# Two transformer layers: window and differential attention, convolutional gated feed-forward

A Trainium2 kernel in Tile, and a series of changes to it. Each change is traced through the code, then its result is given.

The kernel keeps the transposed activations in `x_sb` and runs two layers of normalisation, two kinds of attention, output projection and a gated feed-forward block. Most large products are made by `mm3`, which multiplies F32R high and low parts in three matmuls that accumulate in one PSUM bank. All weights but the first two units stream through `emit_unit`: a DMA from the sync queue fills a `wr` tile, the Scalar engine makes the high part, and the Vector or GPSIMD engine makes the low part. `next_unit` emits these units up to `AHEAD` units before use and hands them out by index. Python generators, woven by `weave`, set the code order of attention and projections, while Tile derives semaphores and slot releases from the reads and writes of each tile.

## The inputs

The reference program's inputs, by name, type and shape:

~~~text
x: float32 [1, 512, 1024]
g_attn: float32 [2, 1024]
w_in: float32 [2, 1024, 2304]
qn_a: float32 [2, 64]
kn_a: float32 [2, 64]
sink: float32 [2, 8]
qn_b: float32 [2, 64]
kn_b: float32 [2, 64]
lq1: float32 [2, 64]
lk1: float32 [2, 64]
lq2: float32 [2, 64]
lk2: float32 [2, 64]
subln: float32 [2, 128]
w_out: float32 [2, 1024, 1024]
g_ffn: float32 [2, 1024]
w_up: float32 [2, 1024, 5632]
conv_w: float32 [2, 3, 2816]
conv_b: float32 [2, 2816]
w_down: float32 [2, 2816, 1024]
~~~

## The kernel

This version passes the check below.

~~~python
import math
from contextlib import ExitStack
import numpy as np
import concourse.bass as bass
import concourse.tile as tile
from concourse import mybir
from concourse._compat import with_exitstack
F32 = mybir.dt.float32
F32R = mybir.dt.float32r
AF = mybir.ActivationFunctionType
ALU = mybir.AluOpType
AX = mybir.AxisListType.X
P = 128
S = 512
D = 1024
NK = D // P
NT = S // P
DEPTH = 2
HD = 64
D_FF = 2816
NF = D_FF // P
EPS = 1e-6
NEG = -1e30
FF_PARTS = ((0, 12), (12, 22))
CHUNKS = ("akv", "aq0", "aq1", "bv0", "bq0", "bk0", "bv1", "bq1", "bk1")
CW = 256
ATT = 92.0
AHEAD = 3
LAG = 2
RP = 4
SMP = 12
EARLY_IN = 4
FIRST_MM = 1
N_COL = NK + NK + 3 * NF + NF + 1
N_ROW = 4 * HD + 8 + 4 * HD
@with_exitstack
def kernel_body(
    ctx: ExitStack,
    tc: tile.TileContext,
    xT: bass.AP,
    w_in: bass.AP,
    w_out0: bass.AP,
    w_out1: bass.AP,
    w_up: bass.AP,
    w_down: tuple,
    col_par: bass.AP,
    row_par: bass.AP,
    rope: bass.AP,
    mask: bass.AP,
    ident_in: bass.AP,
    out: bass.AP,
    depth: int = DEPTH,
):
    nc = tc.nc
    PSUM = bass.MemoryType.PSUM
    const = ctx.enter_context(tc.tile_pool(name="const", bufs=1))
    sb = ctx.enter_context(tc.tile_pool(name="sb", bufs=1))
    ps = ctx.enter_context(tc.tile_pool(name="ps", bufs=1, space=PSUM))
    def pair(name):
        return sb.tile([P, 2, S], F32R, tag="pair", bufs=8, name=name)
    def keep(name):
        return sb.tile([P, 2, S], F32R, tag="keep", bufs=10, name=name)
    def hid(name, part):
        return sb.tile([P, S], F32R, tag=f"hid{part}", bufs=NK, name=name)
    def prob(name):
        return sb.tile([P, 2, S], F32R, tag="prob", bufs=4, name=name)
    def tmp(name, n=S):
        return sb.tile([P, S + 16], F32, tag="tmp", bufs=8, name=name)[:, :n]
    def rp(name):
        return sb.tile([P, 2, CW], F32, tag="rp", bufs=RP, name=name)
    def small(name, n):
        return sb.tile([P, n], F32, tag="small", bufs=28, name=name)
    def smp(name, n):
        return sb.tile([P, n], F32, tag="smp", bufs=SMP, name=name)
    def mm(name):
        return ps.tile([P, S], F32, tag="mm", bufs=2, name=name)
    def at(name):
        return ps.tile([P, S], F32, tag="at", bufs=2, name=name)
    def sc2(name):
        return ps.tile([P, 2, S], F32, tag="sc", bufs=1, name=name)
    def accum(name):
        return ps.tile([P, S], F32, tag="acc", bufs=1, name=name)
    def tq(name):
        return ps.tile([P, S], F32, tag="tq", bufs=1, name=name)
    cyc = {"i": 0}
    def wide(name):
        cyc["i"] += 1
        i = cyc["i"] % 5
        return sc2(name)[:, 0] if i == 4 else (mm, at)[i % 2](name)
    def turn(name):
        cyc["i"] += 1
        return (mm, at)[cyc["i"] % 2](name)
    def run(gen):
        for _ in gen:
            pass
    def chain(*gens):
        for g in gens:
            yield from g
    def weave(*tracks):
        live = [[g, total, 0.0, None] for g, total in tracks]
        while live:
            free = [v for v in live if v[3] is None or v[3]()]
            tr = min(free, key=lambda v: v[2] / v[1])
            try:
                step = next(tr[0])
                tr[3] = step if callable(step) else None
                if tr[3] is None:
                    tr[2] += step
            except StopIteration:
                live.remove(tr)
    x_sb = [const.tile([P, S], F32, name=f"x{k}") for k in range(NK)]
    x_v = xT.rearrange("(k p) s -> p k s", p=P)
    out_v = out.rearrange("(k p) s -> p k s", p=P)
    ident = const.tile([P, P], F32, name="ident")
    cols = const.tile([P, DEPTH, N_COL + 7], F32, name="cols")
    rope_sb = const.tile([P, 2, NT, HD], F32, name="rope_sb")
    mask_sb = const.tile([P, 3 * P], F32, name="mask_sb")
    unit = const.tile([P, 16], F32, name="unit")
    ones, nhalf, warm, gate, zero = (unit[:, i:i + 1] for i in range(5))
    nc.gpsimd.memset(ones, 1.0)
    nc.gpsimd.memset(nhalf, -0.5)
    nc.gpsimd.memset(zero, 0.0)
    c0 = NK
    c1 = c0 + NK
    c2 = c1 + 3 * NF
    c3 = c2 + NF
    units = []
    for l in range(depth):
        for c in range(len(CHUNKS)):
            for u in range(2):
                units.append((w_in[l, c, u], (4, CW), "in" if c < EARLY_IN else "inb"))
        for d in range(4):
            units.append((w_out0[l, d], (8, P), "out"))
        for p in range(2):
            for d in range(2):
                units.append((w_out1[l, p, d], (8, P), "out"))
        for pi, (f0, f1) in enumerate(FF_PARTS):
            for f in range(f0, f1):
                for j in range(2):
                    units.append((w_up[l, f, j], (NK, P), "up"))
            for d in range(NK):
                for u in range(2):
                    units.append((w_down[pi][l, d, u], ((f1 - f0) // 2, P), "down"))
    state = {"emitted": 0, "used": 0}
    ready = []
    def emit_unit():
        i = state["emitted"]
        src, (k, n), kind = units[i]
        raw = sb.tile([P, k, n], F32, tag="wr", bufs=2, name=f"wr{i}")
        hi = sb.tile([P, k, n], F32R, tag="wh", bufs=3, name=f"wh{i}")
        lo = sb.tile([P, k, n], F32R, tag="wl", bufs=3, name=f"wl{i}")
        nc.sync.dma_start(raw, src)
        eng = nc.gpsimd if kind in ("inb", "out") else nc.vector
        split(eng, hi, lo, raw)
        ready.append((hi, lo))
        state["emitted"] += 1
    def split(eng, hi, lo, raw):
        nc.scalar.copy(hi, raw)
        eng.tensor_tensor(out=lo, in0=raw, in1=hi, op=ALU.subtract)
    def next_unit():
        while state["emitted"] < min(len(units), state["used"] + 1 + AHEAD):
            emit_unit()
        u = ready[state["used"]]
        state["used"] += 1
        return u
    def mm3(acc, a, b, start, stop):
        nc.tensor.matmul(acc, lhsT=a[0], rhs=b[0], start=start, stop=False)
        nc.tensor.matmul(acc, lhsT=a[0], rhs=b[1], start=False, stop=False)
        nc.tensor.matmul(acc, lhsT=a[1], rhs=b[0], start=False, stop=stop)
    class Norm:
        def __init__(self, l, base, name):
            self.l, self.base, self.name = l, base, name
            self.x = []
            self.hi = [None] * NK
            self.lo = [None] * NK
            self.first = l == 0 and base == 0
            self.part = sb.tile([P, S], F32, tag="tab", bufs=3, name=f"{name}_sum")
        def add(self, k, x):
            g = cols[:, self.l, self.base + k:self.base + k + 1]
            self.hi[k] = hid(f"{self.name}_h{k}", 0)
            self.lo[k] = hid(f"{self.name}_l{k}", 1)
            nc.scalar.activation(self.hi[k], x, AF.Copy, scale=g)
            nc.vector.scalar_tensor_tensor(out=self.lo[k], in0=x, scalar=g, in1=self.hi[k],
                                           op0=ALU.mult, op1=ALU.subtract)
            self.x.append(x)
        def square(self, k):
            sq = self.part if k == 0 else tmp(f"{self.name}_q{k}")
            nc.scalar.activation(sq, self.x[k], AF.Square, **({"scale": gate} if self.first else {}))
            if k:
                eng = nc.vector if self.first else nc.gpsimd
                eng.tensor_tensor(out=self.part, in0=self.part, in1=sq, op=ALU.add)
        def rms(self):
            acc = accum(f"{self.name}_ss")
            for t in range(NT):
                nc.tensor.matmul(acc[:, t:t + 1], lhsT=self.part[:, t * P:(t + 1) * P], rhs=ones,
                                 start=True, stop=True)
            v = small(f"{self.name}_v", NT)
            nc.vector.tensor_scalar(out=v, in0=acc[:, 0:NT], scalar1=1.0 / D, scalar2=EPS,
                                    op0=ALU.mult, op1=ALU.add)
            r = small(f"{self.name}_r", NT)
            rsqrt(r, v)
            return r
    def rsqrt(o, i):
        e = nhalf if len(i.shape) == 2 else nhalf.unsqueeze(2)
        nc.gpsimd.tensor_tensor(out=o, in0=i, in1=e.broadcast_to(list(i.shape)), op=ALU.pow)
    def split_out(hi, lo, src):
        split(nc.vector, hi, lo, src)
    nc.scalar.activation(warm, ones, AF.Copy, scale=ones)
    nc.sync.dma_start(cols[:, :, :N_COL], col_par)
    first_w = [[sb.tile([P, 4, CW], dt, tag=tag, bufs=b, name=f"{tag}_f{i}")
                for dt, tag, b in ((F32, "prob", 4), (F32R, "wh", 3), (F32R, "wl", 3))] for i in range(2)]
    for k in range(NK):
        nc.sync.dma_start(x_sb[k], x_v[:, k])
        nc.sync.dma_start(first_w[k // 4][0][:, k % 4], units[k // 4][0][:, k % 4])
    state.update(emitted=2, used=2)
    ready.extend([None, None])
    nc.sync.dma_start(ident, ident_in)
    norm = Norm(0, 0, "na0")
    first_banks = []
    for tp in range(2):
        b = mm(f"pj0_akv_{tp}")
        nc.tensor.matmul(b, lhsT=zero.broadcast_to([P, P]), rhs=zero.broadcast_to([P, S]), start=True, stop=False)
        first_banks += [b[:, i * CW:(i + 1) * CW] for i in range(2)]
    for k in range(NK):
        norm.add(k, x_sb[k])
        raw, hi, lo = (v[:, k % 4] for v in first_w[k // 4])
        split(nc.vector, hi, lo, raw)
        for t in range(NT):
            mm3(first_banks[t], (norm.hi[k][:, t * P:(t + 1) * P], norm.lo[k][:, t * P:(t + 1) * P]),
                (hi, lo), False, k == NK - 1 and t % 2 == 1)
    emit_unit()
    emit_unit()
    nc.vector.tensor_scalar(out=gate, in0=ready[-1][1][:, 0, :1], scalar1=1.0, scalar2=1.0, op0=ALU.max, op1=ALU.min)
    nc.sync.dma_start(rope_sb, rope)
    nc.sync.dma_start(mask_sb, mask)
    for k in range(NK):
        norm.square(k)
    for l in range(depth):
        lam_init = 0.8 - 0.6 * math.exp(-0.3 * l)
        rows = sb.tile([P, N_ROW + 8], F32, tag="rows", bufs=1, name=f"rows{l}")[:, :N_ROW]
        nc.sync.dma_start(rows, row_par[l:l + 1, :].partition_broadcast(P))
        tabs = [None] * 4
        def make_tabs(which):
            for i in which:
                tabs[i] = sb.tile([P, 2, NT, HD], F32, tag="tab", bufs=3, name=f"tab{l}_{i}")
                g = rows[:, i * HD:(i + 1) * HD]
                nc.gpsimd.tensor_tensor(out=tabs[i][:, 0], in0=rope_sb[:, 0],
                                  in1=g.unsqueeze(1).broadcast_to([P, NT, HD]), op=ALU.mult)
                for h in range(2):
                    gs = rows[:, i * HD + 32 * (1 - h):i * HD + 32 * (1 - h) + 32]
                    nc.gpsimd.tensor_tensor(out=tabs[i][:, 1, :, 32 * h:32 * h + 32],
                                      in0=rope_sb[:, 1, :, 32 * h:32 * h + 32],
                                      in1=gs.unsqueeze(1).broadcast_to([P, NT, 32]), op=ALU.mult)
        make_tabs((1, 0))
        if l:
            make_tabs((2, 3))
        sink = rows[:, 256:264]
        nsink = sb.tile([P, 8], F32, tag="nsink", bufs=2, name=f"nsink{l}")
        nc.vector.tensor_scalar(out=nsink, in0=sink, scalar1=-1.0, scalar2=None, op0=ALU.mult)
        lv = rows[:, 264:264 + 256].rearrange("p (a b d) -> p a b d", a=2, b=2)
        lprod = tmp(f"lprod{l}")[:, :2 * HD]
        lp = lprod.rearrange("p (a d) -> p a d", a=2)
        nc.vector.tensor_tensor(out=lp, in0=lv[:, :, 0], in1=lv[:, :, 1], op=ALU.mult)
        ldot = small(f"ldot{l}", 2)
        nc.vector.tensor_reduce(out=ldot, in_=lp, axis=AX, op=ALU.add)
        lexp = small(f"lexp{l}", 2)
        nc.scalar.activation(lexp, ldot, AF.Exp)
        nlam = sb.tile([P, 1], F32, tag="nlam", bufs=2, name=f"nlam{l}")
        nc.vector.tensor_scalar(out=nlam, in0=lexp[:, 1:2], scalar1=lexp[:, 0:1], scalar2=lam_init,
                                op0=ALU.subtract, op1=ALU.subtract)
        if l:
            r_tok = norm.rms()
        h_in = norm
        def project(name, done, alloc):
            w = [next_unit(), next_unit()]
            for tp in range(NT // 2):
                bank = alloc(f"pj{l}_{name}_{tp}").rearrange("p (t c) -> p t c", t=2)
                bank = [bank[:, i] for i in range(2)]
                for i in range(2):
                    t = 2 * tp + i
                    for k in range(NK):
                        mm3(bank[i], (h_in.hi[k][:, t * P:(t + 1) * P], h_in.lo[k][:, t * P:(t + 1) * P]),
                            (w[k // 4][0][:, k % 4, :], w[k // 4][1][:, k % 4, :]), k == 0, k == NK - 1)
                        if k % 4 == 3:
                            if i and k == NK - 1:
                                done(bank, tp)
                            yield 1.3
        def scaled(name, bank, tp):
            raw = rp(name)
            for i in range(2):
                nc.scalar.activation(raw[:, i], bank[i], AF.Copy, scale=r_tok[:, 2 * tp + i:2 * tp + i + 1])
            return raw
        def qk_out(raw, tp, tab, dst, nm, rq):
            n = raw.shape[2]
            nh = n // HD
            nm = f"{nm}{l}_{tp}"
            t2 = slice(2 * tp, 2 * tp + 2)
            sq = rp(f"sq_{nm}")[:, :, :n]
            nc.scalar.activation(sq, raw, AF.Square)
            heads = lambda v: v.rearrange("p t (h d) -> p t h d", d=HD)
            ss = smp(f"ss_{nm}", 2 * nh).rearrange("p (t h) -> p t h", t=2)
            nc.vector.tensor_reduce(out=ss, in_=heads(sq), axis=AX, op=ALU.add)
            sv = smp(f"sv_{nm}", 2 * nh).rearrange("p (t h) -> p t h", t=2)
            if rq is None:
                nc.vector.tensor_scalar(out=sv, in0=ss, scalar1=1.0 / HD, scalar2=EPS, op0=ALU.mult, op1=ALU.add)
                rs = smp(f"rs_{nm}", 2 * nh).rearrange("p (t h) -> p t h", t=2)
            else:
                nc.vector.tensor_scalar(out=sv, in0=ss, scalar1=EPS * HD, scalar2=None, op0=ALU.add)
                rs = rq
            rsqrt(rs, sv)
            tb = sq
            for i in range(2):
                sv_ = tab[:, 1, 2 * tp + i].rearrange("p (two d) -> p two d", two=2).unsqueeze(1).broadcast_to([P, nh, 2, 32])
                (nc.vector if nm[1] == "a" else nc.gpsimd).tensor_tensor(
                    out=tb[:, i].rearrange("p (h two d) -> p h two d", two=2, d=32),
                    in0=raw[:, i].rearrange("p (h two d) -> p h two d", two=2, d=32)[:, :, ::-1, :],
                    in1=sv_, op=ALU.mult)
            cv = tab[:, 0, t2].unsqueeze(2).broadcast_to([P, 2, nh, HD])
            nc.gpsimd.tensor_tensor(out=heads(raw), in0=heads(raw), in1=cv, op=ALU.mult)
            nc.gpsimd.tensor_tensor(out=raw, in0=raw, in1=tb, op=ALU.add)
            if rq is None:
                nc.vector.tensor_tensor(out=heads(raw), in0=heads(raw), in1=rs.unsqueeze(3).broadcast_to([P, 2, nh, HD]),
                                        op=ALU.mult)
            nb = n // P
            tr = tq(f"tr_{nm}")[:, :nb * CW].rearrange("p (b q) -> p b q", b=nb)
            for b in range(nb):
                for i in range(2):
                    nc.tensor.transpose(tr[:, b, i * P:(i + 1) * P], raw[:, i, b * P:(b + 1) * P], ident)
            o = slice(tp * CW, (tp + 1) * CW)
            split_out(dst[0][:, :, o], dst[1][:, :, o], tr)
        def v_out(src, hi, lo, t):
            nc.scalar.activation(hi, src, AF.Copy, scale=r_tok[:, t:t + 1])
            nc.vector.scalar_tensor_tensor(out=lo, in0=src, scalar=r_tok[:, t:t + 1], in1=hi,
                                           op0=ALU.mult, op1=ALU.subtract)
        ka_t, va_t = keep(f"ka{l}"), keep(f"va{l}")
        ka = (ka_t[:, 0], ka_t[:, 1])
        va = (va_t[:, 0], va_t[:, 1])
        def akv_done(bank, tp):
            raw = scaled(f"raw_kv{l}_{tp}", bank, tp)
            split_out(*(v[:, tp * CW:(tp + 1) * CW].rearrange("p (t d) -> p t d", t=2) for v in va), raw[:, :, P:])
            qk_out(raw[:, :, :P], tp, tabs[1], [v.unsqueeze(1) for v in ka], "ka", None)
        if l:
            run(project("akv", akv_done, turn))
        rqa = sb.tile([P, NT, 4, 2], F32, tag="rqa", bufs=1, name=f"rqa{l}")
        rqb = sb.tile([P, NT, 4, 2], F32, tag="rqb", bufs=1, name=f"rqb{l}")
        qa = [(pair(f"qah{l}_{i}"), pair(f"qal{l}_{i}")) for i in range(2)]
        def proj_a(i, alloc):
            yield from project(f"aq{i}", lambda bank, tp: qk_out(
                scaled(f"raw_qa{i}{l}_{tp}", bank, tp), tp, tabs[0], qa[i], f"qa{i}",
                rqa[:, 2 * tp:2 * tp + 2, 2 * i:2 * i + 2, :].rearrange("p t a b -> p t (a b)")), alloc)
        qk = {}
        if l:
            run(proj_a(0, turn))
        else:
            p0 = proj_a(0, at)
            for _ in range(FIRST_MM):
                next(p0)
            r_tok = norm.rms()
            for tp in range(2):
                akv_done(first_banks[2 * tp:2 * tp + 2], tp)
                next(p0)
            make_tabs((2, 3))
            run(p0)
        run(proj_a(1, turn if l else lambda nm: (lambda n: sc2(n)[:, 0], turn)[int(nm[-1])](nm)))
        y_hi = [None] * 8
        y_lo = [None] * 8
        ya = [(keep(f"yh{l}_{i}"), keep(f"yl{l}_{i}")) for i in range(2)]
        for i in range(4):
            y_hi[i], y_lo[i] = ya[i // 2][0][:, i % 2], ya[i // 2][1][:, i % 2]
        def a_scores(ip, qb):
            kb0, kb1 = max(qb - 1, 0), min(qb + 2, NT)
            n = (kb1 - kb0) * P
            m0 = (kb0 - qb + 1) * P
            nm = f"a{l}_{ip}_{qb}"
            q, k = qa[ip], ka
            mx = small(f"mx_{nm}", 4)
            so = []
            for i in range(2):
                scp = sc2(f"sc_{nm}_{i}")
                sc = (scp[:, 0], scp[:, 1])
                for j, (u, v) in enumerate(((0, 0), (0, 1), (1, 0))):
                    for g in range(2):
                        rs = slice(g * HD, (g + 1) * HD)
                        nc.tensor.matmul(sc[g][:, :n], lhsT=q[u][rs, i, qb * P:(qb + 1) * P],
                                         rhs=k[v][rs, kb0 * P:kb1 * P], start=j == 0, stop=j == 2)
                for g in range(2):
                    s = tmp(f"so_{nm}_{i}_{g}")
                    nc.vector.tensor_tensor_reduce(out=s[:, :n], in0=sc[g][:, :n], in1=mask_sb[:, m0:m0 + n],
                                                   op0=ALU.add, op1=ALU.max, scale=1.0, scalar=-3.0e38,
                                                   accum_out=mx[:, 2 * i + g:2 * i + g + 1])
                    so.append(s)
                yield 1.0
            by_g = lambda v: v.rearrange("p (g i) -> p i g", g=2)[:, 2 * ip:2 * ip + 2, :]
            pairs = lambda v: v.rearrange("p (i g) -> p i g", g=2)
            rq = rqa[:, qb, 2 * ip:2 * ip + 2, :]
            ngm = small(f"ng_{nm}", 4)
            nc.vector.tensor_tensor(out=pairs(mx), in0=pairs(mx), in1=rq, op=ALU.mult)
            nc.vector.scalar_tensor_tensor(out=pairs(ngm), in0=pairs(mx), scalar=-1.0, in1=by_g(nsink),
                                           op0=ALU.mult, op1=ALU.min)
            dn = small(f"dn_{nm}", 4)
            nc.vector.tensor_tensor(out=pairs(dn), in0=pairs(ngm), in1=by_g(sink), op=ALU.add)
            es = small(f"es_{nm}", 4)
            nc.scalar.activation(es, dn, AF.Exp)
            ls = small(f"ls_{nm}", 4)
            for i in range(4):
                nc.scalar.activation(so[i][:, :n], so[i][:, :n], AF.Exp, bias=ngm[:, i:i + 1],
                                     scale=rqa[:, qb, 2 * ip + i // 2, i % 2:i % 2 + 1],
                                     accum_out=ls[:, i:i + 1])
            nc.vector.tensor_tensor(out=ls, in0=ls, in1=es, op=ALU.add)
            rl = small(f"rl_{nm}", 4)
            nc.vector.reciprocal(rl, ls)
            for i in range(4):
                nc.vector.tensor_scalar(out=so[i][:, :n], in0=so[i][:, :n], scalar1=rl[:, i:i + 1], scalar2=None,
                                        op0=ALU.mult)
            a_so[ip, qb] = so
        def a_values(ip, qb):
            kb0, kb1 = max(qb - 1, 0), min(qb + 2, NT)
            nkb = kb1 - kb0
            nm = f"a{l}_{ip}_{qb}"
            so = a_so.pop((ip, qb))
            pv = accum(f"pv_{nm}")
            pb = []
            for b in range(nkb):
                tr = at(f"pt_{nm}_{b}")
                for g in range(2):
                    for i in range(2):
                        o = (2 * g + i) * P
                        nc.tensor.transpose(tr[:, o:o + P], so[2 * i + g][:, b * P:(b + 1) * P], ident)
                pt = prob(f"p_{nm}_{b}")
                split_out(pt[:, 0], pt[:, 1], tr)
                pb.append((pt[:, 0], pt[:, 1]))
                yield 0.5
            for b in range(nkb):
                kb = kb0 + b
                mm3(pv, (va[0][:, kb * P:(kb + 1) * P], va[1][:, kb * P:(kb + 1) * P]), pb[b],
                    b == 0, b == nkb - 1)
                yield 0.65
            for g in range(2):
                rs = slice(g * HD, (g + 1) * HD)
                o = slice(qb * P, (qb + 1) * P)
                split_out(ya[ip][0][rs, :, o], ya[ip][1][rs, :, o],
                          pv[rs, g * 2 * P:(g + 1) * 2 * P].rearrange("p (a q) -> p a q", q=P))
        a_so = {}
        vb = {}
        def bv_done(half, bank, tp):
            v = keep(f"vb{l}_{half}_{tp}")
            vb[half, tp] = (v[:, 0], v[:, 1])
            for i in range(2):
                o = slice(i * CW, (i + 1) * CW)
                v_out(bank[i], v[:, 0, o], v[:, 1, o], 2 * tp + i)
        b_st = {}
        def b_scores(half, qb, j):
            h = 2 * half + j
            qp, i = qb // 2, 2 * j + qb % 2
            if i == 0:
                b_st[half, qp] = small(f"bl{l}_{half}_{qp}", 8)
            lsum = b_st[half, qp][:, 2 * i:2 * i + 2]
            nm = f"b{l}_{h}_{qb}"
            mx = small(f"mx_{nm}", 2)
            rq = rqb[:, qb, h, :]
            q, k = qk[half]
            e = []
            scp = sc2(f"sc_{nm}")
            sc = (scp[:, 0], scp[:, 1])
            for i, (u, v) in enumerate(((0, 0), (0, 1), (1, 0))):
                for c in range(2):
                    rs = slice(c * HD, (c + 1) * HD)
                    nc.tensor.matmul(sc[c], lhsT=q[u][rs, j, qb * P:(qb + 1) * P], rhs=k[v][rs, j, :],
                                     start=i == 0, stop=i == 2)
            nc.vector.tensor_reduce(out=mx, in_=scp, axis=AX, op=ALU.max)
            nc.vector.scalar_tensor_tensor(out=mx, in0=mx, scalar=-1.0, in1=rq, op0=ALU.mult, op1=ALU.mult)
            for c in range(2):
                e.append(tmp(f"e_{nm}_{c}"))
                nc.scalar.activation(e[c], sc[c], AF.Exp, bias=mx[:, c:c + 1], scale=rq[:, c:c + 1],
                                     accum_out=lsum[:, c:c + 1])
                yield 0.65
            rl = small(f"rl_{nm}", 1)
            nc.vector.reciprocal(rl, lsum[:, 1:2])
            al = small(f"al_{nm}", 1)
            nc.vector.tensor_scalar(out=al, in0=lsum[:, 0:1], scalar1=rl, scalar2=nlam,
                                    op0=ALU.mult, op1=ALU.mult)
            nc.vector.scalar_tensor_tensor(out=e[0], in0=e[1], scalar=al, in1=e[0], op0=ALU.mult, op1=ALU.add)
            b_st[half, qb, j] = e[0]
        def b_weights(half, qb, j):
            h = 2 * half + j
            w = b_st.pop((half, qb, j))
            if qb % 2 == 0:
                b_st[half, j, "w"] = [prob(f"w{n}_b{l}_{h}_{qb}").rearrange("p a (b q) -> p (a b) q", b=2)
                                      for n in "hl"]
            wt = b_st[half, j, "w"]
            tr = (mm if half and j else at)(f"wt_b{l}_{h}_{qb}")
            for b in range(NT):
                nc.tensor.transpose(tr[:, b * P:(b + 1) * P], w[:, b * P:(b + 1) * P], ident)
            o = slice(qb % 2 * P, qb % 2 * P + P)
            split_out(wt[0][:, :, o], wt[1][:, :, o], tr.rearrange("p (b q) -> p b q", b=NT))
            yield 0.5
        def b_values(half, qp, j):
            if j == 0:
                b_st[half, qp, "acc"] = accum(f"yb{l}_{half}_{qp}")
            yb = b_st[half, qp, "acc"][:, j * CW:(j + 1) * CW]
            wt = b_st.pop((half, j, "w"))
            for b in range(NT):
                vh, vl = (v[:, b % 2 * CW + j * P:b % 2 * CW + j * P + P] for v in vb[half, b // 2])
                mm3(yb, (vh, vl), (wt[0][:, b], wt[1][:, b]), b == 0, b == NT - 1)
                if b % 2:
                    yield 0.7
        def b_norm(half, qp):
            nm = f"yb{l}_{half}_{qp}"
            yb = b_st.pop((half, qp, "acc"))
            y = tmp(f"y_{nm}")
            nc.scalar.activation(y, yb, AF.Copy, scale=cols[:, l, c3:c3 + 1])
            sq = tmp(f"sq_{nm}")
            nc.scalar.activation(sq, yb, AF.Square)
            le = small(f"le_{nm}", 4)
            lsum = b_st.pop((half, qp)).rearrange("p (i c) -> p i c", c=2)[:, :, 0]
            nc.vector.scalar_tensor_tensor(out=le, in0=lsum, scalar=EPS / (1.0 - lam_init) ** 2, in1=lsum,
                                           op0=ALU.mult, op1=ALU.mult)
            yield 0.2
            ss = tq(f"ss_{nm}")
            for i in range(4):
                nc.tensor.matmul(ss[:, i:i + 1], lhsT=sq[:, i * P:(i + 1) * P], rhs=ones, start=True, stop=True)
            rr = small(f"rr_{nm}", 4)
            nc.vector.scalar_tensor_tensor(out=rr, in0=ss[:, :4], scalar=1.0 / (P * (1.0 - lam_init) ** 2), in1=le,
                                           op0=ALU.mult, op1=ALU.add)
            rsqrt(rr, rr)
            yield 0.5
            rt = tq(f"rt_{nm}")
            for i in range(4):
                nc.tensor.matmul(rt[:, i * P:(i + 1) * P], lhsT=rr[:, i:i + 1].broadcast_to([P, P]), rhs=ident,
                                 start=True, stop=True)
            nc.vector.tensor_tensor(out=y, in0=y, in1=rt, op=ALU.mult)
            if qp == 0:
                yh, yl = keep(f"yh{l}_b{half}"), keep(f"yl{l}_b{half}")
                b_st[half, "y"] = (yh, yl)
                for j in range(2):
                    y_hi[4 + 2 * half + j], y_lo[4 + 2 * half + j] = yh[:, j], yl[:, j]
            yh, yl = (v[:, :, qp * CW:(qp + 1) * CW] for v in b_st[half, "y"])
            split_out(yh, yl, y.rearrange("p (j q) -> p j q", j=2))
            b_st["yb", half, qp] = True
            yield 0.5
        def attend():
            seq = [("a", qb, ip) for ip in range(2) for qb in range(NT)]
            seq += [(half, 2 * qp + i, j) for half in range(2) for qp in range(2) for j in range(2) for i in range(2)]
            waiting, norms = [], []
            def values():
                kind, qb, j = waiting.pop(0)
                if kind == "a":
                    yield from a_values(j, qb)
                    if (qb, j) == (NT - 1, 1):
                        b_st["ya"] = True
                    return
                yield from b_weights(kind, qb, j)
                if norms:
                    yield from norms.pop(0)
                if qb % 2:
                    yield from b_values(kind, qb // 2, j)
                    if j:
                        g = b_norm(kind, qb // 2)
                        yield next(g)
                        norms.append(g)
            for kind, qb, j in seq:
                if kind == "a":
                    yield from a_scores(j, qb)
                else:
                    if (qb, j) == (0, 0):
                        yield lambda: ("done", kind) in qk
                    yield from b_scores(kind, qb, j)
                waiting.append((kind, qb, j))
                while len(waiting) > (1 if kind == "a" else LAG):
                    yield from values()
            while waiting:
                yield from values()
            while norms:
                yield from norms.pop(0)
        def proj_b(half):
            qk[half] = ((pair(f"bqh{l}_{half}"), pair(f"bql{l}_{half}")), (pair(f"bkh{l}_{half}"), pair(f"bkl{l}_{half}")))
            yield from project(f"bv{half}", lambda bank, tp: bv_done(half, bank, tp), mm)
            yield from project(f"bq{half}", lambda bank, tp: qk_out(
                scaled(f"raw_bq{half}{l}_{tp}", bank, tp), tp, tabs[2], qk[half][0], f"bq{half}",
                rqb[:, 2 * tp:2 * tp + 2, 2 * half:2 * half + 2, :].rearrange("p t a b -> p t (a b)")), mm)
            yield from project(f"bk{half}", lambda bank, tp: qk_out(
                scaled(f"raw_bk{half}{l}_{tp}", bank, tp), tp, tabs[3], qk[half][1], f"bk{half}", None), mm)
            qk["done", half] = True
        norm = Norm(l, c0, f"nf{l}")
        def out_pass(p, alloc):
            k0, nk = ((0, 4), (4, 2))[p]
            yield lambda: ("ya" if p == 0 else ("yb", 0, 1)) in b_st
            for d in range(NK):
                if d * nk % 8 == 0:
                    w = next_unit()
                acc = alloc(f"wo{l}_{p}_{d}")
                for k in range(nk):
                    kk = d * nk % 8 + k
                    mm3(acc, (w[0][:, kk, :], w[1][:, kk, :]), (y_hi[k0 + k], y_lo[k0 + k]), k == 0, k == nk - 1)
                    if k % 2:
                        yield 1.3
                nc.vector.tensor_tensor(out=x_sb[d], in0=x_sb[d], in1=acc, op=ALU.add)
        def out_last(half, w, alloc):
            yield lambda: ("yb", 1, half) in b_st
            o = slice(half * CW, (half + 1) * CW)
            for d in range(NK):
                acc = alloc(f"wo{l}_2_{half}_{d}")[:, :CW]
                wh, wl = w[d // 4]
                for i, (a, y) in enumerate(((wh, y_hi), (wl, y_hi), (wh, y_lo))):
                    for k in range(2):
                        nc.tensor.matmul(acc, lhsT=a[:, 2 * d % 8 + k, :], rhs=y[6 + k][:, o],
                                         start=i + k == 0, stop=i + k == 3)
                nc.vector.tensor_tensor(out=x_sb[d][:, o], in0=x_sb[d][:, o], in1=acc, op=ALU.add)
                yield 0.65
                if half:
                    norm.add(d, x_sb[d])
                    if d > 1:
                        norm.square(d - 2)
        w_last = []
        def out_tail():
            yield lambda: ("yb", 1, 0) in b_st
            w_last.extend([next_unit(), next_unit()])
            yield from out_last(0, w_last, mm)
        weave((attend(), ATT),
              (chain(proj_b(0), proj_b(1), out_pass(0, mm), out_pass(1, mm), out_tail()), 98.6))
        run(out_last(1, w_last, wide))
        norm.square(NK - 2)
        norm.square(NK - 1)
        r_tok2 = norm.rms()
        rps = accum(f"rps{l}")
        for t in range(NT):
            nc.tensor.matmul(rps[:, t * P:(t + 1) * P], lhsT=r_tok2[:, t:t + 1].broadcast_to([P, P]), rhs=ident,
                             start=True, stop=True)
        rb = tmp(f"rb{l}")
        nc.scalar.copy(rb, rps)
        h = norm
        if l + 1 < depth:
            norm = Norm(l + 1, 0, f"na{l + 1}")
        for pi, (f0, f1) in enumerate(FF_PARTS):
            act = []
            for f in range(f0, f1):
                acc = []
                for j in range(2):
                    w = next_unit()
                    a = wide(f"up{l}_{f}_{j}")
                    for k in range(NK):
                        mm3(a, (w[0][:, k, :], w[1][:, k, :]), (h.hi[k], h.lo[k]), k == 0, k == NK - 1)
                    acc.append(a)
                g = tmp(f"gp{l}_{f}", S + 2)
                nc.gpsimd.memset(g[:, 0:1], 0.0)
                nc.gpsimd.memset(g[:, S + 1:S + 2], 0.0)
                nc.vector.tensor_tensor(out=g[:, 1:S + 1], in0=acc[0], in1=rb, op=ALU.mult)
                cv = tmp(f"cv{l}_{f}")
                cw = [cols[:, l, c1 + j * NF + f:c1 + j * NF + f + 1] for j in range(3)]
                nc.scalar.activation(cv, g[:, 1:S + 1], AF.Identity, scale=cw[1], bias=cols[:, l, c2 + f:c2 + f + 1])
                nc.vector.scalar_tensor_tensor(out=cv, in0=g[:, 0:S], scalar=cw[0], in1=cv, op0=ALU.mult, op1=ALU.add)
                nc.vector.scalar_tensor_tensor(out=cv, in0=g[:, 2:S + 2], scalar=cw[2], in1=cv, op0=ALU.mult, op1=ALU.add)
                nc.scalar.activation(cv, cv, AF.Silu)
                nc.gpsimd.tensor_tensor(out=cv, in0=cv, in1=rb, op=ALU.mult)
                nc.vector.tensor_tensor(out=cv, in0=cv, in1=acc[1], op=ALU.mult)
                a = (pair if f % 2 else keep)(f"act{l}_{f}")
                split_out(a[:, 0], a[:, 1], cv)
                act.append((a[:, 0], a[:, 1]))
            last = pi == len(FF_PARTS) - 1
            for d in range(NK):
                acc = wide(f"dn{l}_{pi}_{d}")
                nk = f1 - f0
                for k in range(nk):
                    if k % (nk // 2) == 0:
                        w = next_unit()
                    kk = k % (nk // 2)
                    mm3(acc, (w[0][:, kk, :], w[1][:, kk, :]), act[k], k == 0, k == nk - 1)
                nc.vector.tensor_tensor(out=x_sb[d], in0=x_sb[d], in1=acc, op=ALU.add)
                if last:
                    if l + 1 < depth:
                        norm.add(d, x_sb[d])
                        if d > 1:
                            norm.square(d - 2)
                        if d == NK - 1:
                            norm.square(d - 1)
                            norm.square(d)
                    else:
                        nc.sync.dma_start(out_v[:, d], x_sb[d])
def _lay_out(inp):
    a = {k: np.asarray(v) for k, v in inp.items()}
    L = DEPTH
    o = {}
    o["xT"] = np.ascontiguousarray(a["x"][0].T)
    heads = [np.arange(h * HD, (h + 1) * HD) for h in range(8)]
    perm_a = np.concatenate([np.concatenate([heads[i], heads[4 + i]]) for i in range(4)])
    qb0, kb0, vb0 = 768, 1280, 1792
    order = np.concatenate([
        np.arange(512, 768), perm_a,
        np.arange(vb0, vb0 + 256), np.arange(qb0, qb0 + 256), np.arange(kb0, kb0 + 256),
        np.arange(vb0 + 256, vb0 + 512), np.arange(qb0 + 256, qb0 + 512), np.arange(kb0 + 256, kb0 + 512)])
    w = a["w_in"][:, :, order].reshape(L, 2, 4, P, len(CHUNKS), CW)
    o["w_in"] = np.ascontiguousarray(w.transpose(0, 4, 1, 3, 2, 5))
    rows = np.concatenate([perm_a, np.arange(512, 1024)])
    w = a["w_out"][:, rows, :].reshape(L, 8, P, NK, P)
    o["w_out0"] = np.ascontiguousarray(
        w[:, :4].reshape(L, 4, P, 4, 2, P).transpose(0, 3, 2, 4, 1, 5).reshape(L, 4, P, 8, P))
    o["w_out1"] = np.ascontiguousarray(
        w[:, 4:].reshape(L, 2, 2, P, 2, 4, P).transpose(0, 1, 4, 3, 5, 2, 6).reshape(L, 2, 2, P, 8, P))
    w = a["w_up"].reshape(L, NK, P, 2, NF, P)
    o["w_up"] = np.ascontiguousarray(w.transpose(0, 4, 3, 2, 1, 5))
    w = a["w_down"].reshape(L, NF, P, NK, P)
    for i, (f0, f1) in enumerate(FF_PARTS):
        o[f"w_down{i}"] = np.ascontiguousarray(
            w[:, f0:f1].reshape(L, 2, (f1 - f0) // 2, P, NK, P).transpose(0, 4, 1, 3, 2, 5))
    col = lambda v: v.reshape(L, -1, P).transpose(2, 0, 1)
    o["col_par"] = np.ascontiguousarray(np.concatenate(
        [col(a["g_attn"]), col(a["g_ffn"]), col(a["conv_w"].reshape(L, -1)), col(a["conv_b"]), col(a["subln"])], axis=2))
    o["row_par"] = np.ascontiguousarray(np.concatenate(
        [a[n] for n in ("qn_a", "kn_a", "qn_b", "kn_b", "sink", "lq1", "lk1", "lq2", "lk2")], axis=1))
    return o
def _shape_constants():
    inv = np.float32(1.0) / (np.float32(10000.0) ** (np.arange(0, HD, 2, dtype=np.float32) / np.float32(HD)))
    ang = np.arange(S, dtype=np.float32)[:, None] * inv[None, :].astype(np.float32)
    c, s = np.cos(ang), np.sin(ang)
    tab = np.stack([np.concatenate([c, c], 1), np.concatenate([-s, s], 1)]).astype(np.float32)
    tab = np.ascontiguousarray(tab.reshape(2, NT, P, HD).transpose(2, 0, 1, 3))
    q = np.arange(P)[:, None]
    k = np.arange(P)[None, :]
    m = np.zeros((P, 3, P), np.float32)
    m[:, 0][k < q] = NEG
    m[:, 2][k > q] = NEG
    return {"rope": tab, "mask": m.reshape(P, 3 * P), "ident": np.eye(P, dtype=np.float32)}
def _build(nc, arrays, depth=DEPTH):
    ap = {n: nc.dram_tensor(n, v.shape, F32, kind="ExternalInput").ap() for n, v in arrays.items()}
    out = nc.dram_tensor("outT", (D, S), F32, kind="ExternalOutput").ap()
    with tile.TileContext(nc, schedule_with_timeline_sim=True) as tc:
        kernel_body(
            tc, ap["xT"], ap["w_in"], ap["w_out0"], ap["w_out1"], ap["w_up"],
            tuple(ap[f"w_down{i}"] for i in range(len(FF_PARTS))), ap["col_par"], ap["row_par"],
            ap["rope"], ap["mask"], ap["ident"], out, depth)
def kernel(**inputs):
    import concourse.bacc as bacc
    from concourse.bass_utils import run_bass_kernel_spmd
    arrays = {**_lay_out(inputs), **_shape_constants()}
    nc = bacc.Bacc("TRN2", target_bir_lowering=False, num_devices=1)
    _build(nc, arrays)
    r = run_bass_kernel_spmd(nc, [arrays], core_ids=[0])
    return np.ascontiguousarray(r.results[0]["outT"].T)[None]
~~~

## The check

Each version is built for the chip and then run in the instruction-level simulator with its race detector on. The run must end, and the outputs must be finite and agree with the reference within bounds. A version can fail by a data race (a PSUM bank conflict among them), a semaphore race, a deadlock, NaN or inf, wrong values, a read of memory that it has not written, or a refusal by the build. The simulator fills memory that was never written with NaN and refuses most reads of bytes that still belong to an earlier tile. Tile gives a tile its slot at its first write; tiles of one tag take their slots in the order in which the code first writes them, while other ready work may be reordered; a deadlock over slots is found when the kernel is built.

## Change 1, to the kernel above

~~~diff
--- before.py
+++ after.py
@@ -237,7 +237,7 @@
         norm.square(k)
     for l in range(depth):
         lam_init = 0.8 - 0.6 * math.exp(-0.3 * l)
-        rows = sb.tile([P, N_ROW + 8], F32, tag="rows", bufs=1, name=f"rows{l}")[:, :N_ROW]
+        rows = sb.tile([P, N_ROW], F32, tag="rows", bufs=1, name=f"rows{l}")
         nc.sync.dma_start(rows, row_par[l:l + 1, :].partition_broadcast(P))
         tabs = [None] * 4
         def make_tabs(which):
@@ -268,8 +268,9 @@
         nlam = sb.tile([P, 1], F32, tag="nlam", bufs=2, name=f"nlam{l}")
         nc.vector.tensor_scalar(out=nlam, in0=lexp[:, 1:2], scalar1=lexp[:, 0:1], scalar2=lam_init,
                                 op0=ALU.subtract, op1=ALU.subtract)
-        if l:
-            r_tok = norm.rms()
+        r_tok = norm.rms()
+        if l == 0:
+            make_tabs((2, 3))
         h_in = norm
         def project(name, done, alloc):
             w = [next_unit(), next_unit()]
~~~

The change narrows `rows` to `N_ROW` columns and runs `norm.rms()` for both layers before `project`, adding a `make_tabs((2, 3))` call for layer 0 while the calls in the later `else` branch remain. Two things are to be checked: whether every slice of `rows` lies within `N_ROW` columns, and whether the three `tab` slots come free in order while the later `norm.rms()` still reads `na0_sum`.

`N_ROW` is 4 × 64 + 8 + 4 × 64 = 520. The gains `rows[:, i * HD:(i + 1) * HD]` run to i = 3 and end at column 256, and each `gs` slice stays inside its own 64 columns. `sink` is 256:264 and `lv` is 264:520. The DMA fills all 520 columns, so every slice lies inside the tile and is written.

Tag `tab` has 3 slots, held by `na0_sum`, `tab0_1` and `tab0_0`. The early `tab0_2` needs a release while four matmuls of the second `norm.rms()` still have to read `na0_sum`. Those matmuls need `self.part`, `ones` and the single `acc` bank, which the first call's `tensor_scalar` frees. None needs a table, so they pass the blocked table writes and release `na0_sum`.

The early `tab0_2` and `tab0_3` are never read, because the later call replaces `tabs[2]` and `tabs[3]` before `proj_b`. Each releases after its own writes. The later pair takes that slot and the one `tab0_1` leaves after both `akv_done` calls, so no wait closes a circle.

Verdict: it passes the check.

Result: the version passed the check.

## Change 2, to the kernel above

~~~diff
--- before.py
+++ after.py
@@ -275,11 +275,10 @@
             w = [next_unit(), next_unit()]
             for tp in range(NT // 2):
                 bank = alloc(f"pj{l}_{name}_{tp}").rearrange("p (t c) -> p t c", t=2)
-                bank = [bank[:, i] for i in range(2)]
                 for i in range(2):
                     t = 2 * tp + i
                     for k in range(NK):
-                        mm3(bank[i], (h_in.hi[k][:, t * P:(t + 1) * P], h_in.lo[k][:, t * P:(t + 1) * P]),
+                        mm3(bank[:, i], (h_in.hi[k][:, t * P:(t + 1) * P], h_in.lo[k][:, t * P:(t + 1) * P]),
                             (w[k // 4][0][:, k % 4, :], w[k // 4][1][:, k % 4, :]), k == 0, k == NK - 1)
                         if k % 4 == 3:
                             if i and k == NK - 1:
~~~

The change leaves `bank` in `project` as one rearranged view instead of a list of two slices, and indexes it as `bank[:, i]` in the `mm3` call. Two things are to be checked: whether `bank[:, i]` names the same PSUM columns as the former list element, and whether `bank[i]` in `scaled` and `bv_done` still selects all 128 partitions of one `CW`-wide half.

The rearranged view has shape [128, 2, 256], with `t` in the middle dimension. `bank[:, i]` keeps all partitions and takes columns 256·i to 256·i + 255, which is exactly what the list element named. The `mm3` accumulation is therefore unchanged.

`done(bank, tp)` now hands on the view itself. `scaled` indexes it as `bank[i]`, and a single index on the view cuts dimension 0. The Trainium skill's page "SBUF — State Buffer" states that an operand's partitions come from dim 0 alone, for PSUM operands too. So `bank[0]` is partition 0 with its two halves, shape [2, 256], and the 2 stands where the partitions belong.

Layer 0's akv product escapes, because `first_banks` is still a list of slices. `p0` has taken three steps when `run(p0)` starts; its fourth step finishes i = 1, k = 7 and calls `done` for aq0. There `nc.scalar.activation(raw[:, i], bank[i], ...)` pairs an output of 128 partitions with an input of 2, and the instruction cannot be built.

Verdict: the build refuses it.

Result: the version was refused by the build.

~~~text
AssertionError: activation partition size mismatch: AP[0] has 128 partitions, AP[1] has 2 partitions
  line 347, in proj_a: yield from project(f"aq{i}", lambda bank, tp: qk_out(
  line 285, in project: done(bank, tp)
  line 348, in <lambda>: scaled(f"raw_qa{i}{l}_{tp}", bank, tp), tp, tabs[0], qa[i], f"qa{i}",
  line 290, in scaled: nc.scalar.activation(raw[:, i], bank[i], AF.Copy, scale=r_tok[:, 2 * tp + i:2 * tp + i + 1])
~~~

## Change 3, to the kernel above

~~~diff
--- before.py
+++ after.py
@@ -207,8 +207,8 @@
         split(nc.vector, hi, lo, src)
     nc.scalar.activation(warm, ones, AF.Copy, scale=ones)
     nc.sync.dma_start(cols[:, :, :N_COL], col_par)
-    first_w = [[sb.tile([P, 4, CW], dt, tag=tag, bufs=b, name=f"{tag}_f{i}")
-                for dt, tag, b in ((F32, "prob", 4), (F32R, "wh", 3), (F32R, "wl", 3))] for i in range(2)]
+    first_w = [[sb.tile([P, 4, CW], dt, tag=tag, bufs=b, name=f"{tag}{i}")
+                for dt, tag, b in ((F32, "wr", 2), (F32R, "wh", 3), (F32R, "wl", 3))] for i in range(2)]
     for k in range(NK):
         nc.sync.dma_start(x_sb[k], x_v[:, k])
         nc.sync.dma_start(first_w[k // 4][0][:, k % 4], units[k // 4][0][:, k % 4])
~~~

The change moves the two raw tiles of `first_w` from tag `prob` to tag `wr` with two slots, and shortens the names of the `first_w` tiles. Two things are to be checked: whether both `wr` slots are released by the startup `split` calls before `emit_unit` needs them, and whether the new names stay distinct from those that `emit_unit` gives.

`first_w[0][0]` and `first_w[1][0]` take both `wr` slots at their first DMAs, for k = 0 and k = 4. Their only readers are the `split` calls of the startup loop: one `nc.scalar.copy` and one Vector subtract per k, with k = 0 to 3 for the first tile and 4 to 7 for the second. These need the raw data, and their outputs go to the two `wh` and two `wl` tiles, which fit in three slots each. None needs anything that `emit_unit` makes.

The first `emit_unit` stands after the loop. Its DMA into `wr2` waits for the k = 3 readers, and the next one, into `wr3`, for the k = 7 readers. Both waits point backwards in the code, so no circle forms. The tiles also match in size: 4 × 256 elements is the largest unit, equal to 8 × 128.

The new names are `wr0`, `wr1`, `wh0`, `wh1`, `wl0` and `wl1`. `emit_unit` numbers by `state["emitted"]`, which starts at 2, so its names begin at `wr2`, `wh2` and `wl2` and stay distinct.

Verdict: it passes the check.

Result: the version passed the check.

## Change 4, on top of change 3

~~~diff
--- before.py
+++ after.py
@@ -30,7 +30,7 @@
 RP = 4
 SMP = 12
 EARLY_IN = 4
-FIRST_MM = 1
+FIRST_MM = 3
 N_COL = NK + NK + 3 * NF + NF + 1
 N_ROW = 4 * HD + 8 + 4 * HD
 @with_exitstack
@@ -116,10 +116,9 @@
     rope_sb = const.tile([P, 2, NT, HD], F32, name="rope_sb")
     mask_sb = const.tile([P, 3 * P], F32, name="mask_sb")
     unit = const.tile([P, 16], F32, name="unit")
-    ones, nhalf, warm, gate, zero = (unit[:, i:i + 1] for i in range(5))
+    ones, nhalf, warm = (unit[:, i:i + 1] for i in range(3))
     nc.gpsimd.memset(ones, 1.0)
     nc.gpsimd.memset(nhalf, -0.5)
-    nc.gpsimd.memset(zero, 0.0)
     c0 = NK
     c1 = c0 + NK
     c2 = c1 + 3 * NF
@@ -185,7 +184,7 @@
             self.x.append(x)
         def square(self, k):
             sq = self.part if k == 0 else tmp(f"{self.name}_q{k}")
-            nc.scalar.activation(sq, self.x[k], AF.Square, **({"scale": gate} if self.first else {}))
+            nc.scalar.activation(sq, self.x[k], AF.Square)
             if k:
                 eng = nc.vector if self.first else nc.gpsimd
                 eng.tensor_tensor(out=self.part, in0=self.part, in1=sq, op=ALU.add)
@@ -213,24 +212,18 @@
         nc.sync.dma_start(x_sb[k], x_v[:, k])
         nc.sync.dma_start(first_w[k // 4][0][:, k % 4], units[k // 4][0][:, k % 4])
     state.update(emitted=2, used=2)
-    ready.extend([None, None])
     nc.sync.dma_start(ident, ident_in)
     norm = Norm(0, 0, "na0")
-    first_banks = []
-    for tp in range(2):
-        b = mm(f"pj0_akv_{tp}")
-        nc.tensor.matmul(b, lhsT=zero.broadcast_to([P, P]), rhs=zero.broadcast_to([P, S]), start=True, stop=False)
-        first_banks += [b[:, i * CW:(i + 1) * CW] for i in range(2)]
+    first_banks = [turn(f"pj0_akv_{t}")[:, :CW] for t in range(NT)]
     for k in range(NK):
         norm.add(k, x_sb[k])
         raw, hi, lo = (v[:, k % 4] for v in first_w[k // 4])
         split(nc.vector, hi, lo, raw)
         for t in range(NT):
             mm3(first_banks[t], (norm.hi[k][:, t * P:(t + 1) * P], norm.lo[k][:, t * P:(t + 1) * P]),
-                (hi, lo), False, k == NK - 1 and t % 2 == 1)
+                (hi, lo), k == 0, k == NK - 1)
     emit_unit()
     emit_unit()
-    nc.vector.tensor_scalar(out=gate, in0=ready[-1][1][:, 0, :1], scalar1=1.0, scalar2=1.0, op0=ALU.max, op1=ALU.min)
     nc.sync.dma_start(rope_sb, rope)
     nc.sync.dma_start(mask_sb, mask)
     for k in range(NK):
@@ -352,7 +345,8 @@
         if l:
             run(proj_a(0, turn))
         else:
-            p0 = proj_a(0, at)
+            two = sc2("pj0_aq0")
+            p0 = proj_a(0, lambda nm: two[:, int(nm[-1])])
             for _ in range(FIRST_MM):
                 next(p0)
             r_tok = norm.rms()
@@ -361,7 +355,7 @@
                 next(p0)
             make_tabs((2, 3))
             run(p0)
-        run(proj_a(1, turn if l else lambda nm: (lambda n: sc2(n)[:, 0], turn)[int(nm[-1])](nm)))
+        run(proj_a(1, turn))
         y_hi = [None] * 8
         y_lo = [None] * 8
         ya = [(keep(f"yh{l}_{i}"), keep(f"yl{l}_{i}")) for i in range(2)]
@@ -723,7 +717,7 @@
 def _build(nc, arrays, depth=DEPTH):
     ap = {n: nc.dram_tensor(n, v.shape, F32, kind="ExternalInput").ap() for n, v in arrays.items()}
     out = nc.dram_tensor("outT", (D, S), F32, kind="ExternalOutput").ap()
-    with tile.TileContext(nc, schedule_with_timeline_sim=True) as tc:
+    with tile.TileContext(nc, schedule_with_timeline_sim=True, trace_sim=True) as tc:
         kernel_body(
             tc, ap["xT"], ap["w_in"], ap["w_out0"], ap["w_out1"], ap["w_up"],
             tuple(ap[f"w_down{i}"] for i in range(len(FF_PARTS))), ap["col_par"], ap["row_par"],
~~~

The change gives each startup akv product its own bank through `turn`, removes `zero`, `gate` and the `ready` placeholders, moves layer 0's aq0 banks to one `sc2` tile, sets `FIRST_MM` to 3 and enables `trace_sim`. Two things are to be checked: whether `r_tok` is set before `p0` first reaches its `done` callback, and whether `ready[state["used"]]` is the unit that `next_unit` must return.

`project` yields four times per bank, after k = 3 and k = 7 for each `i`, and `done(bank, tp)` stands just before the fourth yield. With `FIRST_MM` at 3, the opening `next(p0)` calls stop at the third. `r_tok = norm.rms()` runs next, so the first `scaled` finds `r_tok` set.

`state.update(emitted=2, used=2)` remains, but `ready` now starts empty. The two `emit_unit` calls put units 2 and 3 at `ready[0]` and `ready[1]`, so `ready[n]` holds unit n + 2 from then on. aq0 takes `ready[2]`, which is unit 4 and belongs to aq1. Each later projection up to bq1 likewise receives the next chunk's weights, and as all chunks have shape (4, CW), no shape objects there.

bk1 takes `ready[16]` and `ready[17]`, which are units 18 and 19. In layer 0 `w_in` supplies 9 × 2 = 18 units, 0 to 17, so these come from `w_out0` with shape (8, P). In bk1's first `mm3`, `bank[i]` has 256 columns and the weight slice as `rhs` has 128, so that matmul cannot be built.

Verdict: the build refuses it.

Result: the version was refused by the build.

~~~text
AssertionError: matmul output free dimension mismatch: expected 128 (rhs free dimension), but got 256
  line 98, in chain: yield from g
  line 575, in proj_b: yield from project(f"bk{half}", lambda bank, tp: qk_out(
  line 275, in project: mm3(bank[i], (h_in.hi[k][:, t * P:(t + 1) * P], h_in.lo[k][:, t * P:(t + 1) * P]),
  line 166, in mm3: nc.tensor.matmul(acc, lhsT=a[0], rhs=b[0], start=start, stop=False)
~~~

## Change 5, to the kernel above

~~~diff
--- before.py
+++ after.py
@@ -213,24 +213,18 @@
         nc.sync.dma_start(x_sb[k], x_v[:, k])
         nc.sync.dma_start(first_w[k // 4][0][:, k % 4], units[k // 4][0][:, k % 4])
     state.update(emitted=2, used=2)
-    ready.extend([None, None])
     nc.sync.dma_start(ident, ident_in)
     norm = Norm(0, 0, "na0")
-    first_banks = []
-    for tp in range(2):
-        b = mm(f"pj0_akv_{tp}")
-        nc.tensor.matmul(b, lhsT=zero.broadcast_to([P, P]), rhs=zero.broadcast_to([P, S]), start=True, stop=False)
-        first_banks += [b[:, i * CW:(i + 1) * CW] for i in range(2)]
+    first_banks = [turn(f"pj0_akv_{t}")[:, :CW] for t in range(NT)]
     for k in range(NK):
         norm.add(k, x_sb[k])
         raw, hi, lo = (v[:, k % 4] for v in first_w[k // 4])
         split(nc.vector, hi, lo, raw)
         for t in range(NT):
             mm3(first_banks[t], (norm.hi[k][:, t * P:(t + 1) * P], norm.lo[k][:, t * P:(t + 1) * P]),
-                (hi, lo), False, k == NK - 1 and t % 2 == 1)
+                (hi, lo), k == 0, k == NK - 1)
     emit_unit()
     emit_unit()
-    nc.vector.tensor_scalar(out=gate, in0=ready[-1][1][:, 0, :1], scalar1=1.0, scalar2=1.0, op0=ALU.max, op1=ALU.min)
     nc.sync.dma_start(rope_sb, rope)
     nc.sync.dma_start(mask_sb, mask)
     for k in range(NK):
~~~

The change gives each startup akv product its own bank through `turn`, started by its first matmul, and deletes the zero matmuls, the `ready.extend` line and the instruction that computes `gate`. Two things are to be checked: whether `ready[state["used"]]` is the unit that `next_unit` must return, and whether `gate` is written before `norm.square` uses it as a scale.

`state.update(emitted=2, used=2)` still counts the two startup units, but nothing now stands in `ready` for them. After two `emit_unit` calls `ready[0]` is unit 2 and `ready[1]` is unit 3, and the offset of two persists. aq0 reads `ready[2]`, unit 4, which is aq1's weight. Every chunk from aq0 to bq1 gets its successor's weights, all shaped (4, CW).

Layer 0's w_in units end at 17, since 9 chunks give 2 each. `proj_b(1)` reaches bk1 with `used` at 16, and `ready[16]` is unit 18, the first of `w_out0`, shaped (8, P). Its slice `[:, k % 4, :]` is 128 columns wide as `rhs`, against a `bank[i]` of 256, so bk1's first matmul in `mm3` is refused.

`gate` is column 3 of `unit`. The memsets write columns 0, 1 and 4, and `warm` is column 2, so column 3 is never written, yet `norm.square` uses it as `scale` for `na0`. That second fault would show only once instructions execute; the shape is checked earlier, while they are being built.

Verdict: the build refuses it.

Result: the version was refused by the build.

~~~text
AssertionError: matmul output free dimension mismatch: expected 128 (rhs free dimension), but got 256
  line 98, in chain: yield from g
  line 575, in proj_b: yield from project(f"bk{half}", lambda bank, tp: qk_out(
  line 276, in project: mm3(bank[i], (h_in.hi[k][:, t * P:(t + 1) * P], h_in.lo[k][:, t * P:(t + 1) * P]),
  line 167, in mm3: nc.tensor.matmul(acc, lhsT=a[0], rhs=b[0], start=start, stop=False)
~~~

## Change 6, to the kernel above

~~~diff
--- before.py
+++ after.py
@@ -361,7 +361,7 @@
                 next(p0)
             make_tabs((2, 3))
             run(p0)
-        run(proj_a(1, turn if l else lambda nm: (lambda n: sc2(n)[:, 0], turn)[int(nm[-1])](nm)))
+        run(proj_a(1, turn))
         y_hi = [None] * 8
         y_lo = [None] * 8
         ya = [(keep(f"yh{l}_{i}"), keep(f"yl{l}_{i}")) for i in range(2)]
@@ -723,7 +723,7 @@
 def _build(nc, arrays, depth=DEPTH):
     ap = {n: nc.dram_tensor(n, v.shape, F32, kind="ExternalInput").ap() for n, v in arrays.items()}
     out = nc.dram_tensor("outT", (D, S), F32, kind="ExternalOutput").ap()
-    with tile.TileContext(nc, schedule_with_timeline_sim=True) as tc:
+    with tile.TileContext(nc, schedule_with_timeline_sim=True, trace_sim=True) as tc:
         kernel_body(
             tc, ap["xT"], ap["w_in"], ap["w_out0"], ap["w_out1"], ap["w_up"],
             tuple(ap[f"w_down{i}"] for i in range(len(FF_PARTS))), ap["col_par"], ap["row_par"],
~~~

The change allocates both of layer 0's aq1 banks through `turn` instead of taking the first from `sc2`, and passes `trace_sim=True` to `TileContext`. Two things are to be checked: whether the `at` and `mm` slots that `turn` now picks are released by earlier readers without a circular wait, and whether the shifted `cyc` count still gives simultaneously live `wide` and `turn` tiles enough slots.

In layer 0 nothing before aq1 advances `cyc`: `first_banks` call `mm` directly and `p0` uses `at`. So `turn` gives `at` for tp = 0 and `mm` for tp = 1. In `at`, the new tile is third of two slots, after `pj0_aq0_0` and `pj0_aq0_1`, and waits for the two activations in `scaled` that read `pj0_aq0_0`. In `mm` it follows `pj0_akv_0` and `pj0_akv_1`, and waits for the activations that `akv_done` issues for tp = 0. Those readers precede aq1 in the code and use none of its results, so no circle forms.

`cyc` now leaves layer 0's aq1 at 2 instead of 1. `wide` maps the remainders 0 to 4 to mm, at, mm, at, sc, so any two successive calls land in different tags, at every phase. The feed-forward loop holds just two such tiles, `acc[0]` and `acc[1]`, and reads both before the next pair. `out_last` and the down products read each tile before the next call. Layer 1's six `turn` calls alternate `mm` and `at`, and `done` reads each bank before the following one, so the slots suffice.

Verdict: it passes the check.

Result: the version passed the check.
